# A change to a kernel

A Trainium2 kernel in raw Bass. Each change is traced through the code before it is run; then its result is given, and at the end why.

## The inputs

From the reference program:

~~~python
D_MODEL = 2048
BATCH = 1
SEQ = 256
DEPTH = 1
POOL_WINDOWS = (2, 4, 8, 16)
POOL_GROUPS = 4
POOL_WIDTH = D_MODEL // 2
POOL_GROUP_DIM = POOL_WIDTH // POOL_GROUPS
GLA_HEADS = 4
GLA_KEY_DIM = D_MODEL // 2
GLA_VALUE_DIM = D_MODEL
GLA_HEAD_K = GLA_KEY_DIM // GLA_HEADS
GLA_HEAD_V = GLA_VALUE_DIM // GLA_HEADS
GLA_GATE_RANK = 16
GLA_GATE_TAU = 16.0
GLA_CHUNK = 64
D_FF = -(-8 * D_MODEL // (3 * 256)) * 256
N_BRANCHES = 2
EPS = 1e-6
IN_SIZES = (POOL_WIDTH, GLA_KEY_DIM, GLA_KEY_DIM, GLA_VALUE_DIM, GLA_GATE_RANK, GLA_VALUE_DIM, N_BRANCHES * D_MODEL)
D_IN = sum(IN_SIZES)
DEPTH_2 = 2
MEM_TOKENS = 256
ROPE_THETA = 10000.0
Q_BLOCK = 128
MLA_HEADS = D_MODEL // 256
QK_NOPE_DIM = 128
QK_ROPE_DIM = 64
QK_HEAD_DIM = QK_NOPE_DIM + QK_ROPE_DIM
V_HEAD_DIM = 128
Q_LORA_RANK = D_MODEL // 4
KV_LORA_RANK = D_MODEL // 8
MLA_WIDTH = MLA_HEADS * V_HEAD_DIM
CONV_WIDTH = D_MODEL // 4
CONV_K = 3
MEM_HEADS = 4
MEM_HEAD_DIM = D_MODEL // 16
def setup_inputs(seed=0):
    out = dict(first_inputs(seed))
    for name, value in second_inputs(seed + 1).items():
        if name != "x":
            out[name + "_2"] = value
    return out
def setup_inputs(seed=0):
    import zlib
    import numpy as np
    out = dict(_drawn_inputs(seed))
    spreads = {}
    factors = {'b_branch_gates': 8.0,
     'q_norm_g_2': 8.0,
     'kv_norm_g_2': 8.0,
     'mem_norm_g_2': 8.0,
     'post_norm_g_2': 3.627}
    for name, (base, spread) in spreads.items():
        noise = np.random.default_rng([zlib.crc32(name.encode()), seed]).standard_normal(out[name].shape)
        drawn = base * np.exp(spread * noise) if base else spread * noise
        out[name] = __import__('jax').numpy.asarray(drawn.astype(out[name].dtype))
    for name, factor in factors.items():
        out[name] = (out[name] * factor).astype(out[name].dtype)
    return out
~~~

## The kernel

This version passes the check below. Parts that the changes do not touch are left out, as marked.

~~~python
from contextlib import ExitStack
import numpy as np
import concourse.bass as bass
from concourse import mybir
F32 = mybir.dt.float32
F32R = mybir.dt.float32r
I32 = mybir.dt.int32
ACT = mybir.ActivationFunctionType
ALU = mybir.AluOpType
AX = mybir.AxisListType
T = 256
DM = 2048
# ... lines 13 to 67 left out
def weight_groups(a):
# ... lines 69 to 109 left out
    for l in range(2):
# ... lines 111 to 113 left out
        def uq(j):
            add(f"uq{l}{j}", "qlT", w_q, 384 * j, 384, range(4), ev=("a", 2))
        def ukv(j):
# ... lines 117 to 140 left out
class Plan:
# ... lines 142 to 144 left out
        self.first, self.end, self.evac, self.slabs, self.slab_at = {}, {}, {}, [], []
        self.split, self.loaded = [], []
# ... lines 147 to 164 left out
        self.steps = n
        J = len(self.slabs)
        self.slot = [j % NSPLIT if j < J - NLAST // 2 else NSPLIT + j - (J - NLAST // 2) for j in range(J)]
    def ahead(self, step):
        if not step:
            return 0
        j = self.slab_at[min(step, self.steps) - 1]
# ... lines 172 to 180 left out
SQ = counted([*((f"h{h}", 2) for h in range(4)), ("wo0", 2), ("wo1", 2), ("wo2", 2), ("wo3", 2),
              ("r0", 8), *((f"d{c}", 2) for c in range(4)), ("r1", 8),
              *((f"{n}0", 2) for n in ("ql", "kv")), *((f"o0{c}", 2) for c in range(4)), ("r2", 8),
              *((f"{n}1", 2) for n in ("ql", "kv")), *((f"o1{c}", 2) for c in range(4))])
RS = counted([("x", 1), *((f"h{h}{i}", 1) for h in range(4) for i in range(2)), ("mem", 1), ("wo", 1), ("r0", 1),
              ("ffn", 1), ("r1", 1), ("ql0", 1), ("kv0", 1), ("lay0", 1), ("r2", 1), ("ql1", 1), ("kv1", 1),
              ("lay10", 1), ("lay11", 1)])
SC = {"wo": 2, "ffn": 4, "lay0": 6, "lay1": 8}
RP = counted([("tab", 21), *(x for l in range(2) for x in ((f"kv{l}", 7), *((f"uq{l}{j}", 6) for j in range(4))))])
BETWEEN = ("mv1", "mk1")
ADDS, TURNS = (4, 6, 8, 11), 9
MEM_FROM, MEM_LOADS, MEM_SPLITS = ("d30", "o00"), ((-16, -15, 6, 10), (4, 5, 14, 20)), ((1, 5, 12, 16), (8, 12, 20, 26))
# ... lines 193 to 202 stand in the diff
    def __init__(self, engine):
        self.engine, self.seen = engine, {}
    def wait_ge(self, sem, value):
        if self.seen.get(id(sem), 0) < value:
            self.seen[id(sem)] = value
            self.engine.wait_ge(sem, value)
class Memory:
    pass
def buffers(nc, ctx):
    m = Memory()
    base = 1152
    def at(name, shape, off, dt=F32):
        return nc.alloc_sbuf_tensor_at(name, shape, dt, offset=base + int(off * 1024))
    def halves(name, nk, off_h, off_l):
        return at(name + "h", [128, nk, T], off_h, F32R), at(name + "l", [128, nk, T], off_l, F32R)
    RA, RB, RC = 68, 100, 132
    m.pm = [ctx.enter_context(nc.psum_tensor(f"pm{i}", [128, 2, 512], F32)) for i in range(2)]
    m.pb = {i: ctx.enter_context(nc.psum_tensor(f"pb{i}", [128, 512], F32)) for i in (4, 5, 6, 7)}
# ... lines 221 to 273 left out
    m.MST = [at("mst0", [128, 2, 512], 188), at("mst1", [128, 2, 512], RC + 44)]
    m.memA = [halves("memA0", 8, RA, RA + 16), halves("memA1", 8, RA + 8, 208)]
    m.memB = [halves("memB0", 8, RC + 44, RC + 60), halves("memB1", 8, RC + 52, RC + 68)]
    m.memS = [[at(f"memS{n}{i}", [128, 4, T], o) for i, o in enumerate((first, 4.5))] for n, first in ((0, 196), (1, 208))]
    m.facc = at("facc", [128, 2, DM], RC + 16)
    m.FST = [at(f"fst{i}", [128, 2, 512], RC + 32 + 4 * i) for i in range(2)]
    m.fT = [halves("fT0", 12, RA, RA + 12), halves("fT1", 12, RC + 40, RC + 52)]
# ... lines 281 to 285 left out
    m.yT = halves("yT", 16, RA, RA + 16)
    m.qlT = halves("qlT", 4, RA + 8, RA + 24)
    m.kvT = halves("kvT", 2, RA + 6, RA + 22)
    m.qT = [halves(f"qT{i}", 2, RC + 16 + 4 * i, RC + 18 + 4 * i) for i in range(2)]
    m.qTr = [halves(f"qTr{i}", 1, RC + 24 + 2 * i, RC + 25 + 2 * i) for i in range(2)]
    m.kT = [halves(f"kT{i}", 2, RC + 28 + 4 * i, RC + 30 + 4 * i) for i in range(2)]
    m.qmT = halves("qmT", 4, RC + 28, RC + 32)
    m.mkS = halves("mkS", 4, RC + 36, RC + 40)
    m.vt = at("vt", [128, 2, 8, 128], RC + 36)
    m.gates = [at(f"gt{i}", [128, 2, 512], RC + 44 + 4 * i) for i in range(4)]
# ... lines 296 to 301 stand in the diff
    m.rtmp = [at(f"rt{i}", [128, 2, 2, 32], 220 + 0.5 * i) for i in range(4)]
    m.cosT = at("cosT", [128, 2, 32], 222)
    m.sinT = at("sinT", [128, 2, 32], 222.25)
    m.invf = at("invf", [128, 32], 222.5)
    m.posi = at("posi", [128, 2], 222.625, I32)
    m.WO2 = at("WO2", [128, 2, DM], RC + 16)
    m.BC3 = at("BC3", [128, DM], RC + 36)
    m.uT = [at(f"uT{l}", [128, 4, T], 200 + 8 * l) for l in range(2)]
    m.cT = [at(f"cT{l}", [128, 4, T], 204 + 8 * l) for l in range(2)]
    m.acts = {"hT": m.hT, "paT": m.paT, "mixT": m.mixT, "memT": m.memT, "x2T": m.x2T, "fT0": m.fT[0], "fT1": m.fT[1],
              "xT3": m.xT3, "qlT": m.qlT, "kvT": m.kvT, "yT": m.yT}
# ... lines 313 to 316 left out
    m.neg_half, m.pf, m.ones, m.first = stat(2), stat(2), stat(1), stat(1)
# ... lines 318 to 345 left out
def piece(k):
    return next(i for i, (_, end) in enumerate(PIECES) if k < end)
def ready(p, act, k, layer):
    if act in ("hT", "x2T", "xT3"):
        n = {"hT": 0, "x2T": 0, "xT3": 16 * (layer + 1)}[act]
        return ("hT_l" if act == "hT" else "xt_l"), n + k + 1
    if act in ("paT", "oT"):
        return act + "_l", k + 1
    if act == "mixT":
        return "mix_l", k // 2 + 1
    if act in ("memT", "memA", "memB"):
        return "mem_l", k // 4 + 1 if act == "memT" else {"memA": 4, "memB": 20}[act] + k + 1
    if act in ("qlT", "kvT"):
        return act[:2] + "_l", (4 if act == "qlT" else 2) * layer + k + 1
# ... lines 360 to 366 stand in the diff
    x_in = a["x"].rearrange("b (h p) d -> p (b h) d", p=128)
    def load(j):
        g, kts, _ = p.slabs[j]
        r = m.raw[j % NRAW][:, 0:len(kts) * g.n].rearrange("p (k n) -> p k n", n=g.n)
        o = 0
        for ap, n in g.cols:
            if j >= NRAW:
                w.wait_ge(s["lo"], p.split[j - NRAW])
            e.dma_start(r[:, :, o:o + n], ap[kts[0] * 128:(kts[-1] + 1) * 128, :].rearrange("(k p) n -> p k n", p=128)
                        ).then_inc(s[f"raw{j % NRAW}"], 16)
            o += n
    def load_x(i):
        k = slice(*PIECES[i])
        e.dma_start(m.xT[:, k, :], a["xT"][:, k, :]).then_inc(s[f"d_t{i}"], 16)
    def spread(dst, src):
        e.dma_start(dst[:, :], src.broadcast_to([128, DM])).then_inc(s["d_bc"], 16)
    def memory_again(n):
        for c in range(4):
# ... lines 385 to 391 stand in the diff
                w.wait_ge(s["f_l"], 22)
            e.dma_start(m.memS[n][c % 2][:, :, :], a["memT"][:, 4 * c:4 * c + 4, :]).then_inc(s[f"d_m{c}"], 16)
    def across(src, sem, at0, waits):
        for a in range(4):
            for r in range(4):
                if r % 2 == 0:
                    yield at0 + 2 * a + r // 2
# ... lines 399 to 402 left out
    def background():
# ... lines 404 to 433 left out
        w.wait_ge(s["mm"], p.end["ya3"])
# ... lines 435 to 441 left out
        for c in range(4):
            yield 483 + 3 * c
            w.wait_ge(s["mm"], p.end["yb3"])
# ... lines 445 to 450 left out
        w.wait_ge(s["mm"], p.end["mv0"])
        spread(m.BC2, a["norm_ffn_post"])
        yield from memory_again(0)
        for l in range(2):
            yield p.first[f"ql{l}"] + ROUNDS[5][2] + 2
            w.wait_ge(s["pv"], 12 * l + 12)
# ... lines 457 to 465 left out
    bg = background()
    due = next(bg)
    step = 0
    for j in range(NRAW, len(p.slabs)):
        while p.ahead(step) < j - NRAW:
            step += 1
        while due < step:
            due = next(bg, p.steps)
        load(j)
    while due < p.steps:
        due = next(bg, p.steps)
# ... lines 477 to 521 left out
def tensor_program(nc, s, m, p):
    e = nc.tensor
    w = Waits(e)
    pb, ident = m.pb, m.ident
    bank = {}
# ... lines 527 to 529 left out
    def turn(b, j, src):
        w.wait_ge(s["d_id"], 16)
        for half in range(2):
            o = j * T + half * 128
            ins = e.transpose(pb[b][:, o:o + 128], src[half], ident[:, :])
        return ins
    def turn_pair(b, src, f0):
        for j in range(2):
            ins = turn(b, j, [src[:, half, (f0 + j) * 128:(f0 + j + 1) * 128] for half in range(2)])
        return ins
    def row_sums(at0, src, sem, value, done, stat):
# ... lines 541 to 544 left out
        for half in range(2):
            ins = e.matmul(pb[5][:, half:half + 1], src[:, half * 128:half * 128 + 128], m.ones, start=True, stop=True)
        ins.then_inc(s[done], 1)
        bank[5] = ("st_v", RS[stat])
    def pool(c):
        for i in range(2):
# ... lines 551 to 555 left out
            for f in range(2):
# ... lines 557 to 559 left out
                ins = e.matmul(pb[4 + i][:, o + 128:o + T], late, win[:, 1, 128:T], start=False, stop=True,
                               skip_group_check=True)
            ins.then_inc(s["pool_m"], 1)
        for i in range(2):
# ... lines 564 to 567 left out
            for f in range(2):
                o, cols = pb[4 + i][:, f * T:(f + 1) * T], slice(f * 128, (f + 1) * 128)
                for h in range(2):
# ... lines 571 to 573 left out
                    ins = e.matmul(o, wh[:, cols], dl, start=False, stop=(h == 1))
# ... lines 575 to 587 left out
    def head(h):
        V, E = m.HV[h], m.E
        at0 = p.end[f"v{h}"]
# ... lines 591 to 594 left out
        for half in range(2):
            for ft in range(2):
                c0, o = h * 256 + ft * 128, half * 256 + ft * 128
                ins = e.matmul(pb[4][:, o:o + 128], m.la[:, half, c0:c0 + 128], m.cM[:, half * 128:half * 128 + 128],
                               start=True, stop=True)
        ins.then_inc(s["sc_m"], 1)
        bank[4] = ("g_c", 2 * h + 1)
        for i in range(2):
# ... lines 603 to 605 left out
            for j in range(4):
                for ft in range(2):
                    ins = e.matmul(pb[4 + i][:, j * 128:j * 128 + 128], E[:, 4 * i + j, 0, ft, :], E[:, 4 * i + j, 1, ft, :],
                                   start=(ft == 0), stop=(ft == 1))
            ins.then_inc(s["lev_m"], 1)
# ... lines 611 to 614 left out
        for half, of in ((0, ((0, 0),)), (1, ((2, 0), (1, 1)))):
            for i, (block, rows) in enumerate(of):
                for n, (x, y) in enumerate(((0, 0), (0, 1), (1, 0))):
                    ins = e.matmul(pb[4 + half][:, :], m.ATS[x][:, block, :], V[y][:, rows, :], start=(i == 0 and n == 0),
                                   stop=(block < 2 and n == 2))
            ins.then_inc(s["av_m"], 1)
        bank[4], bank[5] = ("on_d", 2 * h + 1), ("on_d", 2 * h + 2)
# ... lines 622 to 629 left out
    def mk_turns(l):
        for i in range(2):
# ... lines 632 to 634 left out
            turn_pair(6 + i, m.MST[l], 2 * i).then_inc(s["mk_t"], 1)
# ... lines 636 to 644 left out
    def lat_turns(l, name, n, at0):
        S = m.S2[S2_OF[name]]
# ... lines 647 to 654 left out
    def attention(l, r, which):
        idx = 2 * (6 * l + r)
        if which == 0:
# ... lines 658 to 660 left out
            if r < 2:
# ... lines 662 to 664 left out
                for ln in range(2):
                    h = 2 * r + ln
                    for qh in range(2):
# ... lines 668 to 670 left out
                        ins = e.matmul(o, m.qmT[1][:, h, qs], m.mkS[0][:, h, :], start=False, stop=True)
                    ins.then_inc(s["sc"], 1)
            else:
# ... lines 674 to 676 left out
                w.wait_ge(s["ev_d"], p.evac[f"ukv{l}{r - 2}"])
                (qh_, ql_), (kh_, kl_) = m.qT[j], m.kT[j]
                for ln in range(2):
                    for qh in range(2):
                        o, qs = pb[4 + ln][:, qh * T:qh * T + T], slice(qh * 128, qh * 128 + 128)
# ... lines 682 to 685 left out
                        ins = e.matmul(o, m.qTr[j][ln][:, 0, qs], m.kpeT[1][:, 0, :], start=False, stop=True)
                    ins.then_inc(s["sc"], 1)
        if which == 1:
            for ln in range(2):
                free(6 + ln)
                w.wait_ge(s["ex"], 2 * (idx + ln) + 2)
                for kk in range(2):
                    ins = turn(6 + ln, kk, [m.P[ln][:, qh, kk * 128:kk * 128 + 128] for qh in range(2)])
                ins.then_inc(s["pt_t"], 1)
                bank[6 + ln] = ("pt_c", idx + ln + 1)
        if which == 2:
            for ln in range(2):
                h = 2 * r + ln if r < 2 else 2 * (r - 2) + ln
                w.wait_ge(s["pt_c"], idx + ln + 1)
                for qh in range(2):
                    for kk in range(2):
                        v = m.mv[l][:, kk, h * 128:h * 128 + 128] if r < 2 else m.vt[:, kk, h, :]
                        ins = e.matmul(pb[4 + ln][:, qh * 128:qh * 128 + 128], m.PT[ln][:, kk, qh * 128:qh * 128 + 128], v,
# ... lines 704 to 715 stand in the diff
        w.wait_ge(s["ev_a"], p.evac[f"uq{l}{j}"])
        for f in range(2):
            ins = turn(6, f, [S[:, half, f * 192:f * 192 + 128] for half in range(2)])
        ins.then_inc(s["uq_t"], 1)
        bank[6] = ("uq_l", 4 * l + j + 1)
    def uqr_turn(l, j):
        free(7)
        w.wait_ge(s["rp"], RP[f"uq{l}{j}"])
        turn(7, 0, [m.rope_o[:, half, :] for half in range(2)]).then_inc(s["uqr_t"], 1)
        bank[7] = ("uqr_l", 2 * (4 * l + j + 1))
    def layer(l):
        L = p.first[f"ql{l}"]
        yield from lat_turns(l, "ql", 2, L + 19)
        yield from lat_turns(l, "kv", 1, L + 39)
        yield L + 41
        free(7)
        w.wait_ge(s["rp"], RP[f"kv{l}"])
        turn(7, 0, [m.kpd[:, half, :] for half in range(2)]).then_inc(s["kp_t"], 1)
        bank[7] = ("kp_l", l + 1)
        for i in range(2):
            yield L + 50 + 2 * i
            free(6 + i)
            w.wait_ge(s["ev_a"], p.evac[f"qm{l}"])
            turn_pair(6 + i, m.S2[S2_OF["qm"]], 2 * i).then_inc(s["qm_t"], 1)
# ... lines 740 to 770 left out
        for i in range(2):
            yield L + 186 + i
            free(6 + i)
            w.wait_ge(s["ev_d"], p.evac[f"gb{l}_"])
            turn_pair(6 + i, m.gates[2], 2 * i).then_inc(s["gb_t"], 1)
            bank[6 + i] = ("gbm", 2 * l + i + 1)
    def background():
        yield from row_sums(20, m.xsum, "xrd", 5, "xss", "x")
        yield from pool(0)
        yield from pool(1)
        yield from decay()
        for h in range(4):
            yield from head(h)
        yield from mix_turns()
        yield from row_sums(522, m.msum, "mrd", 5, "mss", "mem")
        yield from mk_turns(0)
        yield from residual_turns(0, [p.end["wo3"] + 21 + i for i in range(8)])
        for l in range(2):
            yield from residual_turns(l + 1, [p.first[BETWEEN[l]] + TURNS + 2 * i for i in range(8)])
            if l:
                yield from mk_turns(1)
            yield from layer(l)
    w.wait_ge(s["warm"], 1)
    for _ in range(9):
        e.matmul(pb[4][:, :], m.warm[:, 0:128], m.warm[:, :], start=True, stop=True)
    bg = background()
    due = next(bg)
    n = 0
    for i, g in enumerate(p.groups):
# ... lines 800 to 803 left out
        for k in g.kts:
            while due <= n:
                due = next(bg, p.steps)
            j = p.slab_at[n]
            h, l = m.wh[p.slot[j]], m.wl[p.slot[j]]
            if k == g.kts[0] and i >= 2:
                before = p.groups[i - 2]
# ... lines 811 to 826 left out
            at0 = (n - p.slabs[j][2]) * g.n
            c = slice(at0, at0 + g.n)
            first, last = k == g.kts[0], k == g.kts[-1]
            if g.swap:
# ... lines 831 to 834 left out
                ins = e.matmul(o, hs, al[:, kk, :], start=False, stop=last)
            elif n == 0:
                for x, y, sem in ((ah, h, "hi"), (al, h, "hT_l"), (ah, l, "lo")):
                    w.wait_ge(s[sem], 1)
                    for half in range(2):
                        ins = e.matmul(acc[:, half, :], x[:, 0, half * 128:half * 128 + 128], y[:, c], start=(sem == "hi"),
                                       stop=False)
            elif g.name.startswith("ukv"):
# ... lines 843 to 848 left out
                for half in range(2):
# ... lines 850 to 852 left out
                    ins = e.matmul(o, al[:, kk, t], h[:, c], start=False, stop=last, skip_group_check=True)
            else:
                for half in range(1 if g.name == LAST else 2):
# ... lines 856 to 859 left out
                    ins = e.matmul(o, al[:, kk, t], h[:, c], start=False, stop=last)
            if g.name != LAST:
                ins.then_inc(s["mm"], 1)
            elif last:
                ins.then_inc(s["half"], 1)
            n += 1
    while due < p.steps:
        due = next(bg, p.steps)
    g = p.g[LAST]
    acc = m.pm[p.groups.index(g) % 2]
    for i, k in enumerate(g.kts):
# ... lines 871 to 875 left out
        e.matmul(acc[:, 1, :], al[:, k, 128:T], h[:, c], start=False, stop=(k == g.kts[-1])).then_inc(s["mm"], 1)
def scalar_program(nc, s, m, xT, lead, p):
# ... lines 878 to 885 left out
    e.activation(m.first, m.ones, ACT.Copy).then_inc(s["sq0"], 1)
# ... lines 887 to 894 left out
    def view(b, n=2):
        return m.pb[b][:, 0:n * T].rearrange("p (n t) -> p n t", t=T)
    def heads_copied(h):
# ... lines 898 to 900 left out
        e.activation(m.HQ[h][:, :, :, :].rearrange("p h f (a t) -> p f h a t", a=4),
                     m.across[:, :, 0:2, :, :].rearrange("p a f h t -> p f h a t"), ACT.Copy).then_inc(s["qk_c"], 1)
        for half in range(2):
            e.activation(m.HK[h][:, 1 - half, :, :].rearrange("p f (a t) -> p f a t", a=4),
                         m.across[:, :, 2:4, half, :].rearrange("p a f t -> p f a t"), ACT.Copy).then_inc(s["qk_c"], 1)
# ... lines 906 to 911 left out
    def high_gain(b, dst, k0, gname, g0, sem):
        w.wait_ge(s["d_gain"], 16)
        for j in range(2):
            e.activation(dst[:, k0 + j, :], view(b)[:, j, :], ACT.Copy, scale=m.gcol(gname, g0 + j)).then_inc(s[sem], 1)
    def taken(i, name, dst, func=ACT.Copy, scale=None, n=512):
        acc = m.pm[p.groups.index(p.g[name]) % 2]
        w.wait_ge(s["mm"], p.end[name])
# ... lines 919 to 921 left out
    def out_squares(name, key, c):
        acc = m.pm[p.groups.index(p.g[name]) % 2]
        w.wait_ge(s["mm"], p.end[name])
        for half in range(2):
            squares(acc[:, half, :], m.ssq[key][:, half * 4 + c:half * 4 + c + 1])
    def out_last(name, dst):
        acc = m.pm[p.groups.index(p.g[name]) % 2]
        for half in range(2):
            e.activation(dst[:, half, part(3)], acc[:, half, :], ACT.Copy).then_inc(s["ev_a"], 1)
    def attention(l, r, which):
        idx = 2 * (6 * l + r)
        if which == 0:
            for ln in range(2):
# ... lines 935 to 957 stand in the diff
        taken(0, f"uq{l}{j}", m.S2[S2_OF[key]], scale=f"ql{l}", n=384)
    def uq_copy(l, j):
        w.wait_ge(s["uq_t"], 4 * l + j + 1)
        if j >= 2:
            w.wait_ge(s["sc"], 12 * l + 2 * j + 2)
        e.activation(m.qT[j % 2][0][:, :, :], view(6), ACT.Copy).then_inc(s["uq_c"], 1)
    def uqr_copy(l, j):
        w.wait_ge(s["uqr_t"], 4 * l + j + 1)
        if j >= 2:
            w.wait_ge(s["sc"], 12 * l + 2 * j + 2)
        for ln in range(2):
            rows = slice(64 * ln, 64 * ln + 64)
            e.activation(m.qTr[j % 2][ln][rows, 0, :], m.pb[7][rows, 0:T], ACT.Copy).then_inc(s["uqr_c"], 1)
    def ukv_taken(l, j):
        name = f"ukv{l}{j}"
        acc = m.pm[p.groups.index(p.g[name]) % 2]
        w.wait_ge(s["mm"], p.end[name])
        w.wait_ge(s["sc"], 12 * l + 4)
        w.wait_ge(s["pv"], 12 * l + 4)
        if j >= 2:
            w.wait_ge(s["sc"], 12 * l + 2 * j + 2)
        e.activation(m.vt[:, :, 2 * j:2 * j + 2, :], acc[:, 1, :].rearrange("p (a h d) -> p a h d", a=2, h=2), ACT.Copy
# ... lines 980 to 982 left out
    def gate_taken(l, g):
        w.wait_ge(s["rstd"], RS[f"r{l + 1}"])
        if l:
            w.wait_ge(s["ys"], 24)
            w.wait_ge(s["gb_t"], 2)
            w.wait_ge(s["mk_t"], 4)
        taken(0, f"gt{l}{g}", m.gates[g], ACT.Silu, f"r{l + 1}")
    def memory_high(n, c):
        yield p.first[MEM_FROM[n]] + MEM_SPLITS[n][c]
        if n:
            w.wait_ge(s["ys"], 24)
            w.wait_ge(s["gb_t"], 2)
        else:
            w.wait_ge(s["mm"], p.end["d23"])
# ... lines 997 to 1000 left out
    def residual_high(r, i, b, gname, over):
        w.wait_ge(s["xt_t"], 8 * r + i + 1)
        w.wait_ge(s["mm"], p.end[over])
# ... lines 1004 to 1008 left out
    def layer(l):
        L = p.first[f"ql{l}"]
# ... lines 1011 to 1019 left out
        if l:
            for i in range(2):
                yield L + 10 + 2 * i
                w.wait_ge(s["mem_l"], 36)
                w.wait_ge(s["mk_t"], 2 + i + 1)
                e.activation(m.mkT[1][:, 2 * i:2 * i + 2, :], view(6 + i), ACT.Copy).then_inc(s["mk_c"], 1)
# ... lines 1026 to 1028 left out
        if l:
            w.wait_ge(s["u_t"], 2)
            w.wait_ge(s["uq_t"], 4)
        taken(0, f"ql{l}", m.S2[0], scale=f"r{r}")
        for half in range(2):
            w.wait_ge(s["ev_a"], p.evac[f"ql{l}"])
            squares(m.S2[0][:, half, :], m.ssq[f"ql{l}"][:, half:half + 1])
        for i in range(2):
            yield L + 20 + i
            w.wait_ge(s["ql_t"], 2 * l + i + 1)
# ... lines 1039 to 1041 left out
        for half in range(2):
            w.wait_ge(s["ev_a"], p.evac[f"kv{l}"])
            squares(m.S2[1][:, half, 0:256], m.ssq[f"kv{l}"][:, half:half + 1])
        yield L + 37
        w.wait_ge(s["rstd"], RS[f"kv{l}"])
# ... lines 1047 to 1050 left out
        w.wait_ge(s["kv_t"], l + 1)
# ... lines 1052 to 1144 left out
    def background():
# ... lines 1146 to 1184 left out
        for h in range(4):
# ... lines 1186 to 1205 left out
            G = m.pb[4][:, :].rearrange("p (h f t) -> p h f t", h=2, f=2)
# ... lines 1207 to 1228 left out
            e.activation(m.ATS[0][:, :, :], m.AT[:, :, :], ACT.Copy).then_inc(s["a_h"], 1)
# ... lines 1230 to 1233 left out
        for c in range(4):
            for br in range(2):
                yield p.end[f"g{'ab'[br]}{c}"] + 2
                G = m.ring[2 * (c % 2) + br]
# ... lines 1238 to 1242 left out
            for i in range(2):
# ... lines 1244 to 1249 left out
                e.activation(m.mixT[0][:, 4 * c + 2 * i:4 * c + 2 * i + 2, :],
                             view(6 + i) if c == 3 else m.turned[:, 2 * i:2 * i + 2, :], ACT.Copy).then_inc(s["mix_h"], 1)
# ... lines 1252 to 1258 left out
        for c in range(4):
            yield 500 + 2 * c
            w.wait_ge(s["mm"], p.end["gb3"])
            w.wait_ge(s[f"d_m{c}"], 16)
            e.activation(m.memT[0][:, 4 * c:4 * c + 4, :], m.memR[c][:, :, :], ACT.Copy).then_inc(s["mem_h"], 1)
# ... lines 1264 to 1276 left out
        for i in range(2):
            yield p.end["mk0"] + 3 + 2 * i
            w.wait_ge(s["mk_t"], i + 1)
            e.activation(m.mkT[0][:, 2 * i:2 * i + 2, :], view(6 + i), ACT.Copy).then_inc(s["mk_c"], 1)
# ... lines 1281 to 1285 left out
        for q, (c0, n) in enumerate(PARTS):
            for c in range(c0, c0 + n):
                yield p.end[f"fg{c}"]
                w.wait_ge(s["rstd"], RS["r0"])
                if c >= 2:
                    w.wait_ge(s["f_t"], c - 1)
                taken(0, f"fg{c}", m.FST[c % 2], ACT.Silu, "r0")
                for i in range(2):
                    yield p.end[f"fu{c}"] + 10 + i
                    k = 4 * (c - c0) + 2 * i
                    w.wait_ge(s["mm"], p.end["mv0"] if q < 2 else p.end[f"d{q - 2}3"])
                    w.wait_ge(s["sq"], SQ["r0"])
                    w.wait_ge(s["f_t"], c + 1)
                    e.activation(m.fT[q % 2][0][:, k:k + 2, :], m.turned[:, 2 * i:2 * i + 2, :], ACT.Copy
                                 ).then_inc(s["f_h"], 1)
            if q == 1:
                for c in range(4):
                    yield p.end[f"d0{c}"]
                    acc = m.pm[p.groups.index(p.g[f"d0{c}"]) % 2]
                    w.wait_ge(s["mm"], p.end[f"d0{c}"])
                    w.wait_ge(s["xr"], 8)
                    e.activation(m.facc[:, :, part(c)], acc[:, :, :], ACT.Copy).then_inc(s["ev_a"], 1)
        for c in range(4):
            yield from memory_high(0, c)
            yield p.end[f"d3{c}"] + (c < 3)
            w.wait_ge(s["ev_d"], p.evac[f"d3{c}"])
            for half in range(2):
# ... lines 1313 to 1326 stand in the diff
            w.wait_ge(s["mm"], p.end["gb1_"])
        elif j >= NSPLIT:
            w.wait_ge(s["mm"], p.slab_end(j - NSPLIT))
        if g.swap:
            e.activation(six(h, len(kts)), once(r, len(kts)), ACT.Copy).then_inc(s["hi"], 1)
        elif g.gain is None:
            n = len(kts) * g.n
            e.activation(h[:, 0:n], r[:, 0:n], ACT.Copy).then_inc(s["hi"], 1)
        else:
            for i, k in enumerate(kts):
                c = slice(i * g.n, (i + 1) * g.n)
                e.activation(h[:, c], r[:, c], ACT.Copy, scale=m.gcol(g.gain, k)).then_inc(s["hi"], 1)
    while due <= p.steps:
        due = next(bg, p.steps + 1)
def vector_program(nc, s, m, p):
# ... lines 1342 to 1344 left out
    def view(b, n=2):
        return m.pb[b][:, 0:n * T].rearrange("p (n t) -> p n t", t=T)
    def turn(src, at0, sem, written, value):
        yield at0
        w.wait_ge(s[written], value)
        for row in range(4):
            of = src[32 * row:32 * row + 32, :, :].rearrange("p h (k r c) -> p h k r c", r=4, c=32)
            for r in range(4):
                if r % 2 == 0:
                    yield at0 + 2 * row + r // 2
                to = m.turned[32 * r:32 * r + 32, :, :].rearrange("p k (h a t) -> p h k a t", h=2, a=4)
                ins = e.transpose(to[:, :, :, row, :], of[:, :, :, r, :])
        ins.then_inc(s[sem], 1)
# ... lines 1358 to 1360 left out
    def low_across(h):
        w.wait_ge(s["d_gain"], 16)
        for k in range(4):
            w.wait_ge(s["oT_h"], 4 * h + k + 1)
            for half in range(2):
                hi, lo = (x[:, k, half * 128:half * 128 + 128].rearrange("p (a t) -> p a t", a=4) for x in m.oT[h])
                ins = e.scalar_tensor_tensor(lo, m.across[:, :, k, half, :], m.gcol("gla", k), hi.bitcast(F32), ALU.mult,
                                             ALU.subtract)
            ins.then_inc(s["oT_l"], 1)
    def low_turned(i, dst, k0, after, value, sem):
        w.wait_ge(s[after], value)
        e.tensor_tensor(dst[1][:, k0:k0 + 2, :], m.turned[:, 2 * i:2 * i + 2, :], dst[0][:, k0:k0 + 2, :].bitcast(F32),
                        ALU.subtract).then_inc(s[sem], 1)
    def low(b, dst, k0, n, after, value, sem):
        w.wait_ge(s[after], value)
        e.tensor_tensor(dst[1][:, k0:k0 + n, :], view(b, n), dst[0][:, k0:k0 + n, :].bitcast(F32), ALU.subtract
                        ).then_inc(s[sem], 1)
    def low_gain(b, dst, k0, gname, g0, after, value, sem):
        w.wait_ge(s["d_gain"], 16)
        w.wait_ge(s[after], value)
        for j in range(2):
            e.scalar_tensor_tensor(dst[1][:, k0 + j, :], view(b)[:, j, :], m.gcol(gname, g0 + j),
                                   dst[0][:, k0 + j, :].bitcast(F32), ALU.mult, ALU.subtract).then_inc(s[sem], 1)
# ... lines 1384 to 1408 left out
    def token_variance(name, sem):
        w.wait_ge(s[sem], 1)
        e.tensor_scalar(m.var[name], m.pb[5][:, 0:2], 1.0 / DM, EPS, ALU.mult, ALU.add).then_inc(s["st_v"], 1)
# ... lines 1412 to 1445 left out
    def residual(l, tag, src, before):
        r, F = l + 1, p.first[BETWEEN[l]]
        for c in range(4):
# ... lines 1449 to 1453 left out
            w.wait_ge(s[before[0]], before[1])
# ... lines 1455 to 1462 left out
    def memory_low(n, c):
        yield p.first[MEM_FROM[n]] + MEM_SPLITS[n][c] + 1
        piece = (m.memA, m.memB)[n][c // 2]
        if n:
            w.wait_ge(s["u_t"], 2)
            w.wait_ge(s["uq_t"], 4)
# ... lines 1469 to 1475 left out
    def rope(src, dst, heads, first):
# ... lines 1477 to 1483 left out
        w.wait_ge(s["rp"], first)
# ... lines 1485 to 1488 left out
        w.wait_ge(s["rp"], first + 2)
        e.tensor_tensor(d1, v[0], v[1], ALU.subtract).then_inc(s["rp"], 1)
        w.wait_ge(s["rp"], first + 4)
        e.tensor_tensor(d2, v[2], v[3], ALU.add).then_inc(s["rp"], 1)
    def rope_tables():
        n = [0]
        def step(fn, *args):
# ... lines 1496 to 1499 left out
        an, q, qh, r = (m.rtmp[i][:, 0, :, :] for i in range(4))
        ql, mk = m.rtmp[0][:, 1, :, :], m.rtmp[1][:, 1, :, :]
# ... lines 1502 to 1524 left out
        step(e.tensor_scalar, r, r, pi, -pi, ALU.min, ALU.max)
    def attention(l, r, which):
        idx = 2 * (6 * l + r)
        scale = 128.0 ** -0.5 if r < 2 else 192.0 ** -0.5
        for ln in range(2):
            n = idx + ln
            mx, nb, ls, rl = m.lane[ln]
            if which == 0:
                w.wait_ge(s["sc"], n + 1)
                e.tensor_reduce(mx, m.pb[4 + ln][:, :].rearrange("p (a k) -> p a k", a=2), AX.X, ALU.max
                                ).then_inc(s["mx"], 1)
                w.wait_ge(s["mx"], 2 * n + 1)
                e.tensor_scalar(nb, mx, -scale, None, ALU.mult).then_inc(s["mx"], 1)
            if which == 1:
                w.wait_ge(s["ex"], 2 * n + 2)
                e.reciprocal(rl, ls).then_inc(s["rl"], 1)
            if which == 2:
                w.wait_ge(s["pt_t"], n + 1)
                e.tensor_copy(m.PT[ln][:, :, :], m.pb[6 + ln][:, :].rearrange("p (k t) -> p k t", k=2)
                              ).then_inc(s["pt_c"], 1)
            if which == 3:
                h = 2 * r + ln if r < 2 else 2 * (r - 2) + ln
                g = 3 if r < 2 else h // 4
# ... lines 1548 to 1560 stand in the diff
        for ln in range(2):
            rows, other = slice(64 * ln, 64 * ln + 64), slice(64 - 64 * ln, 128 - 64 * ln)
            q = m.qTr[j % 2][ln]
            w.wait_ge(s["uqr_c"], 2 * (4 * l + j) + ln + 1)
            e.tensor_tensor(q[other, 0, :], m.pb[7][rows, 0:T], q[rows, 0, :].bitcast(F32), ALU.subtract
                            ).then_inc(s["uqr_l"], 1)
    def uq_rope(l, j):
        S = m.S2[S2_OF[f"uq{j}"]][:, :, 0:384].rearrange("p a (h d) -> p a h d", h=2)
        O = m.rope_o[:, :, :].rearrange("p a (h d) -> p a h d", h=2)
        w.wait_ge(s["ev_a"], p.evac[f"uq{l}{j}"])
        if l or j:
            w.wait_ge(s["uqr_t"], 4 * l + j)
        rope((S[:, :, :, 128:160], S[:, :, :, 160:192]), (O[:, :, :, 0:32], O[:, :, :, 32:64]), 2, RP[f"uq{l}{j}"] - 6)
    def layer(l):
        L = p.first[f"ql{l}"]
        yield p.end[f"ql{l}"]
        variance(f"ql{l}", 512, SQ[f"ql{l}"], False)
        for i in range(2):
            yield L + 20 + i
            low_gain(6 + i, m.qlT, 2 * i, f"q{l}", 2 * i, "ql_h", 4 * l + 2 * i + 2, "ql_l")
        yield p.end[f"kv{l}"]
        variance(f"kv{l}", 256, SQ[f"kv{l}"], False)
        kp = m.S2[1][:, :, 256:320].rearrange("p h (o d) -> p h o d", o=1)
        kd = m.kpd[:, :, 0:64].rearrange("p h (o d) -> p h o d", o=1)
        w.wait_ge(s["ev_a"], p.evac[f"kv{l}"])
        if l:
            w.wait_ge(s["sc"], 12)
        rope((kp[:, :, :, 0:32], kp[:, :, :, 32:64]), (kd[:, :, :, 0:32], kd[:, :, :, 32:64]), 1, RP[f"kv{l}"] - 7)
        w.wait_ge(s["rp"], RP[f"kv{l}"] - 1)
# ... lines 1590 to 1600 left out
        for r in range(6):
# ... lines 1602 to 1619 left out
            if r == 5:
                yield p.end[f"xi{l}"]
                acc = banks(f"xi{l}")
                w.wait_ge(s["mm"], p.end[f"xi{l}"])
                w.wait_ge(s["ev_a"], p.evac[f"gc{l}"])
# ... lines 1625 to 1634 left out
            if 1 <= r <= 4:
# ... lines 1636 to 1638 left out
                e.tensor_tensor(k[1][:, :, :], acc[:, 0, :].rearrange("p (n t) -> p n t", n=2), k[0][:, :, :].bitcast(F32),
                                ALU.subtract).then_inc(s["ev_d"], 1)
# ... lines 1641 to 1643 left out
        for ft in range(4):
# ... lines 1645 to 1652 left out
            before, after = (strided(m.uT[l], ft * T + o, (d, 2), (1, 127)) for o, d in ((1, 127), (0, 129)))
# ... lines 1654 to 1701 left out
    def head(h):
        at0 = p.end[f"v{h}"]
        E, AT, G = m.E, m.AT, m.G
# ... lines 1705 to 1713 left out
        for n, (l, mm) in enumerate(WORKED):
# ... lines 1715 to 1726 left out
            if l != 6:
                to = strided(G, 256 + mm - 1, (257, 2), (2 * mm, 128 // mm), (0, mm))
# ... lines 1729 to 1734 left out
        for n, (l, mm) in enumerate(WORKED):
# ... lines 1736 to 1829 left out
    def background():
# ... lines 1831 to 1857 left out
        for c in range(4):
# ... lines 1859 to 1871 left out
            for br in range(2):
# ... lines 1873 to 1875 left out
                w.wait_ge(s["mm"], p.end[name])
# ... lines 1877 to 1892 left out
        for c in range(3):
            yield p.end[f"wo{c}"]
            scaled_out(f"wo{c}", m.WO, c, m.BC, 16, SQ[f"wo{c}"])
            if c == 1:
                for i in range(4):
                    yield 501 + 2 * i
                    w.wait_ge(s["mem_h"], i + 1)
                    e.tensor_tensor(m.memT[1][:, 4 * i:4 * i + 4, :], m.memR[i][:, :, :],
                                    m.memT[0][:, 4 * i:4 * i + 4, :].bitcast(F32), ALU.subtract).then_inc(s["mem_l"], 1)
# ... lines 1902 to 1920 left out
        for q, (c0, n) in enumerate(PARTS):
            for c in range(c0, c0 + n):
                yield p.end[f"fu{c}"]
                acc, S = banks(f"fu{c}"), m.FST[c % 2]
                w.wait_ge(s["mm"], p.end[f"fu{c}"])
# ... lines 1926 to 1933 left out
            for d in ((1,) if q == 2 else (2, 3) if q == 3 else ()):
                for c in range(4):
# ... lines 1936 to 1940 left out
                    w.wait_ge(s["mm"], p.end[name])
# ... lines 1942 to 1948 left out
                    if d == 3 and c < 3:
                        yield p.end[name] + 1
                        w.wait_ge(s["sq"], SQ[f"d{c}"])
                        w.wait_ge(s["d_bc"], 32)
                        for half in range(2):
                            e.tensor_tensor(m.facc[:, half, part(c)], m.facc[:, half, part(c)], m.BC2[:, part(c)], ALU.mult
                                            ).then_inc(s["fs_d"], 1)
        variance("ffn", DM, SQ["d3"])
        yield from residual(0, "ffn", m.facc, ("fs_d", 6))
        yield from layer(0)
# ... lines 1959 to 1972 stand in the diff
            e.tensor_tensor(six(l, len(kts)), once(r, len(kts)), six(h, len(kts)).bitcast(F32), ALU.subtract
                            ).then_inc(s["lo"], 1)
        elif g.gain is None:
            n = len(kts) * g.n
            e.tensor_tensor(l[:, 0:n], r[:, 0:n], h[:, 0:n].bitcast(F32), ALU.subtract).then_inc(s["lo"], 1)
        else:
            w.wait_ge(s["d_gain"], 16)
            for i, k in enumerate(kts):
                c = slice(i * g.n, (i + 1) * g.n)
                e.scalar_tensor_tensor(l[:, c], r[:, c], m.gcol(g.gain, k), h[:, c].bitcast(F32), ALU.mult, ALU.subtract
                                       ).then_inc(s["lo"], 1)
    while due <= p.steps:
        due = next(bg, p.steps + 1)
def build(nc, a, cst, cpool, gains, out):
    with ExitStack() as ctx:
# ... lines 1988 to 1997 left out
        def _(sync):
# ... lines 1999 to 2040 left out
~~~

## The check

Each version is built for the chip and then run in the instruction-level simulator with its race detector on. The run must end, and the outputs must be finite and agree with the reference within bounds. A version can fail by a data race, a semaphore race, a deadlock, NaN or inf, wrong values, a read of memory that it has not written, or a refusal by the build. The simulator fills memory that was never written with NaN and refuses most reads of bytes that still belong to an earlier tile.

## Change 1, to the kernel above

~~~diff
--- before.py
+++ after.py
@@ -193,10 +193,11 @@
 ROUNDS = ((56, 60, 63, 69), (70, 74, 77, 81), (96, 100, 103, 107), (118, 122, 125, 129), (140, 144, 147, 151),
           (158, 162, 165, 169))
 UQ_N, UQ_R = (71, 91, 113, 135), (79, 95, 117, 139)
-S2_OF = {"ql": 0, "kv": 1, "qm": 0, "uq0": 1, "uq1": 0, "uq2": 0, "uq3": 0, "gc": 0}
+RESULTS = ((1, 4, 12, 80, 100), (3, 4, 0, 128, 148), (4, 2, 4, 151, 164))
+S2_OF = {"ql": 0, "kv": 1, "qm": 0, "uq0": 0, "uq1": 0, "uq2": 0, "uq3": 0, "gc": 0}
 SEMAPHORES = """mm hi lo ev_a ev_d nh sq st_r st_v rstd scl sq0 warm xsq xrd xss msq mrd mss hT_h hT_l pool_m wp_h wp_l dT_h dT paT_h paT_l gu g_h la_m la_d la_a zq zo d_zq d_zo
 qk_c sc_m g_c sd sc_e e_m lev_m dg v_h at_d a_h av_m on_d oT_h oT_l sig mix_d mx_r mix_t mix_h mix_l mem_h mem_l rp rp_a xr xt_t
-xt_h xt_l mk_t mk_c f_t f_h f_l fs_d sc mx ex rl pt_t pt_c pv ys yt_t y_h y_l ql_t ql_h ql_l kv_t kv_h kv_l kp_t kp_c qm_t
+xt_h xt_l mk_t mk_c f_t f_h f_l fs_d sc mx ex rl pt_t pt_c pv ys yq yt_t y_h y_l ql_t ql_h ql_l kv_t kv_h kv_l kp_t kp_c qm_t
 qm_c qm_l mk_h mk_l kp_l uq_t uq_c uq_l uqr_t uqr_c uqr_l kv_s uk_c u_t u_c cv_d gb_t gbm c_h c_l half d_id d_t0 d_t1 d_t2 d_t3 d_t4 d_t5 d_t6 d_gain d_pm d_wp d_wgu d_bg
 d_cm d_bi0 d_bi1 d_bc d_pos d_m0 d_m1 d_m2 d_m3 d_x d_out""".split() + [f"raw{i}" for i in range(NRAW)]
 class Waits:
@@ -296,6 +297,8 @@
     m.S2 = [at(f"s2{i}", [128, 2, 512], RC + 60 + 4 * i) for i in range(2)]
     m.P = [at("P0", [128, 2, T], 4.5), at("P1", [128, 2, T], 6.5)]
     m.PT = [at("PT0", [128, 2, T], 8.5), at("PT1", [128, 2, T], 216)]
+    m.yS = at("yS", [128, 4, 2, 128], RC + 64)
+    m.yR = [at(f"yR{l}", [128, 4, T], (208, 200)[l]) for l in range(2)]
     m.kpeT = halves("kpeT", 1, 10.5, 218)
     m.kpd = at("kpd", [128, 2, 128], 218)
     m.rope_o = at("rope_o", [128, 2, 128], 219)
@@ -360,7 +363,7 @@
     if k in (8, 9, 10, 11):
         return "c_l", 2 * layer + (k - 8) // 2 + 1
     r, ln = ((k - 12) // 2, k % 2) if k >= 12 else (2 + k // 2, k % 2)
-    return "y_l", 12 * layer + 2 * r + ln + 1
+    return "y_l", 5 * layer + (r // 2 + 1 if r < 5 else 4 + ln)
 def sync_program(nc, s, m, a, cst, cpool, gains, out, p):
     e = nc.sync
     w = Waits(e)
@@ -385,7 +388,7 @@
             yield p.first[MEM_FROM[n]] + MEM_LOADS[n][c]
             if n:
                 w.wait_ge(s["mm"], p.end["mv1"])
-                w.wait_ge(s["yt_t"], 12)
+                w.wait_ge(s["y_l"], 5)
             if c >= 2:
                 w.wait_ge(s["mem_l"], 16 * n + 4 + 4 * (c - 1))
             elif n == 0 and c == 1:
@@ -704,12 +707,12 @@
                                        start=(kk == 0), stop=(kk == 1))
                 ins.then_inc(s["pv"], 1)
                 bank[4 + ln] = ("ys", 2 * (idx + ln) + 2)
-        if which == 3:
+        if which == 3 and r == 5:
             for ln in range(2):
                 free(6 + ln)
                 w.wait_ge(s["ys"], 2 * (idx + ln) + 2)
                 turn(6 + ln, 0, [m.P[ln][:, qh, 0:128] for qh in range(2)]).then_inc(s["yt_t"], 1)
-                bank[6 + ln] = ("y_l", idx + ln + 1)
+                bank[6 + ln] = ("y_l", 5 * l + 4 + ln)
     def uq_turn(l, j):
         S = m.S2[S2_OF[f"uq{j}"]]
         free(6)
@@ -935,23 +938,29 @@
                 nb, ls = m.lane[ln][1], m.lane[ln][2]
                 scale = 128.0 ** -0.5 if r < 2 else 192.0 ** -0.5
                 w.wait_ge(s["mx"], 2 * (idx + ln) + 2)
-                if idx:
-                    w.wait_ge(s["yt_t"], idx + ln - 1)
+                if r:
+                    w.wait_ge(s["pt_t"], idx + ln - 1)
+                else:
+                    w.wait_ge(s["yt_t"], 2 * l)
                 for qh in range(2):
                     e.activation(m.P[ln][:, qh, :], m.pb[4 + ln][:, qh * T:qh * T + T], ACT.Exp, bias=nb[:, qh:qh + 1],
                                  scale=scale, accum_out=ls[:, qh:qh + 1]).then_inc(s["ex"], 1)
-        if which == 1:
+        if which == 1 and r == 5:
             for ln in range(2):
-                k = 12 + 2 * r + ln if r < 2 else 2 * (r - 2) + ln
-                if k in (6, 7):
-                    w.wait_ge(s["mm"], p.end[f"ukv{l}3"])
-                w.wait_ge(s["yt_t"], idx + ln + 1)
-                e.activation(m.yT[0][:, k:k + 1, :], view(6 + ln, 1), ACT.Copy).then_inc(s["y_h"], 1)
+                w.wait_ge(s["mm"], p.end[f"ukv{l}3"])
+                w.wait_ge(s["yt_t"], 2 * l + ln + 1)
+                e.activation(m.yT[0][:, 6 + ln:7 + ln, :], view(6 + ln, 1), ACT.Copy).then_inc(s["y_h"], 1)
+    def results():
+        for l in range(2):
+            for u, (_, n, k0, _, split) in enumerate(RESULTS):
+                yield p.first[f"ql{l}"] + split
+                w.wait_ge(s["yq"], 3 * l + u + 1)
+                e.activation(m.yT[0][:, k0:k0 + n, :], m.yR[l][:, 0:n, :], ACT.Copy).then_inc(s["y_h"], 1)
     def uq_taken(l, j):
         key = f"uq{j}"
-        before = {"uq0": ("kv_t", l + 1), "uq1": ("qm_t", 2 * l + 2), "uq2": ("uq_t", 4 * l + 2),
+        before = {"uq0": ("qm_t", 2 * l + 2), "uq1": ("uq_t", 4 * l + 1), "uq2": ("uq_t", 4 * l + 2),
                   "uq3": ("uq_t", 4 * l + 3)}[key]
-        roped = {"uq0": f"kv{l}", "uq1": f"kv{l}", "uq2": f"uq{l}1", "uq3": f"uq{l}2"}[key]
+        roped = {"uq0": f"kv{l}", "uq1": f"uq{l}0", "uq2": f"uq{l}1", "uq3": f"uq{l}2"}[key]
         w.wait_ge(s["rstd"], RS[f"ql{l}"])
         w.wait_ge(s[before[0]], before[1])
         w.wait_ge(s["rp"], RP[roped])
@@ -1313,14 +1322,16 @@
                 squares(m.facc[:, half, part(c)], m.ssq["ffn"][:, half * 4 + c:half * 4 + c + 1])
         for l in range(2):
             yield from layer(l)
-    bg = background()
-    due = next(bg)
+    bg, side = background(), results()
+    due, due_side = next(bg), next(side)
     step = 0
     for j, (g, kts, _) in enumerate(p.slabs):
         while p.ahead(step) < j:
             step += 1
         while due < step:
             due = next(bg, p.steps + 1)
+        while due_side < step:
+            due_side = next(side, p.steps + 1)
         r, h = m.raw[j % NRAW], m.wh[p.slot[j]]
         w.wait_ge(s[f"raw{j % NRAW}"], p.loaded[j])
         if p.slot[j] >= NSPLIT:
@@ -1548,13 +1559,31 @@
                 w.wait_ge(s["pv"], n + 1)
                 w.wait_ge(s["rl"], n + 1)
                 w.wait_ge(s["ev_a"], p.evac[f"gt{l}{g}"])
+                w.wait_ge(s["kv_t"], l + 1)
+                w.wait_ge(s["yq"], 3 * l + r // 2)
                 for qh in range(2):
-                    e.scalar_tensor_tensor(m.P[ln][:, qh, 0:128], m.pb[4 + ln][:, qh * 128:qh * 128 + 128], rl[:, qh:qh + 1],
+                    y = m.P[ln][:, qh, 0:128] if r == 5 else m.yS[:, 2 * (r % 2) + ln, qh, :]
+                    e.scalar_tensor_tensor(y, m.pb[4 + ln][:, qh * 128:qh * 128 + 128], rl[:, qh:qh + 1],
                                            m.gates[g][:, qh, (h % 4) * 128:(h % 4) * 128 + 128], ALU.mult, ALU.mult
                                            ).then_inc(s["ys"], 1)
-            if which == 4:
-                k = 12 + 2 * r + ln if r < 2 else 2 * (r - 2) + ln
-                low(6 + ln, m.yT, k, 1, "y_h", n + 1, "y_l")
+            if which == 4 and r == 5:
+                low(6 + ln, m.yT, 6 + ln, 1, "y_h", 5 * l + 4 + ln, "y_l")
+    def results():
+        for l in range(2):
+            L = p.first[f"ql{l}"]
+            for u, (r, n, k0, at0, split) in enumerate(RESULTS):
+                for i in range(16):
+                    yield L + at0 + (i if n == 4 else i // 2)
+                    w.wait_ge(s["ys"], 4 * (6 * l + r + 1))
+                    w.wait_ge(s["y_l"], 5 * l + u)
+                    a, c = i // 4, i % 4
+                    to = m.yR[l][32 * c:32 * c + 32, 0:n, :].rearrange("p n (h a t) -> p n h a t", h=2, a=4)
+                    ins = e.transpose(to[:, :, :, a, :], m.yS[32 * a:32 * a + 32, 0:n, :, 32 * c:32 * c + 32])
+                ins.then_inc(s["yq"], 1)
+                yield L + split + 2
+                w.wait_ge(s["y_h"], 5 * l + u + 1)
+                e.tensor_tensor(m.yT[1][:, k0:k0 + n, :], m.yR[l][:, 0:n, :], m.yT[0][:, k0:k0 + n, :].bitcast(F32),
+                                ALU.subtract).then_inc(s["y_l"], 1)
     def uq_low(l, j):
         low(6, m.qT[j % 2], 0, 2, "uq_c", 4 * l + j + 1, "uq_l")
     def uqr_low(l, j):
@@ -1959,14 +1988,16 @@
         yield from residual(1, "lay0", m.WO2, ("ev_d", p.evac["o02"]))
         yield from layer(1)
         last_halves()
-    bg = background()
-    due = next(bg)
+    bg, side = background(), results()
+    due, due_side = next(bg), next(side)
     step = 0
     for j, (g, kts, _) in enumerate(p.slabs):
         while p.ahead(step) < j:
             step += 1
         while due < step:
             due = next(bg, p.steps + 1)
+        while due_side < step:
+            due_side = next(side, p.steps + 1)
         r, h, l = m.raw[j % NRAW], m.wh[p.slot[j]], m.wl[p.slot[j]]
         w.wait_ge(s["hi"], p.split[j])
         if g.swap:
~~~

### Trace

1. The hunks in order.
   - Constants: RESULTS holds (r, n, k0, at0, split) three times; S2_OF["uq0"] goes from 1 to 0; semaphore `yq` is added.
   - Buffers: `yS` [128,4,2,128] at RC+64 = 196 KiB, 4 KiB; `yR[l]` [128,4,256] at 208 and 200, 4 KiB each.
   - `ready`: y_l becomes 5 per layer.
   - Sync `memory_again`: `yt_t` ≥ 12 becomes `y_l` ≥ 5.
   - Tensor: the y turns remain only for r == 5; bank value is 5l+4+ln.
   - Scalar: the wait before Exp, the yT copies, `results()`, the `uq_taken` waits, a second generator.
   - Vector: the scaled output goes to yS or P, the low parts, `results()` with 16 transposes, a second generator.

2. Space. `m.S2` entry i sits at RC+60+4i, so S2[0] is 192..196 and S2[1] is 196..200. yS occupies 196..200, exactly S2[1]. yR[0] at 208..212 is uT[1] (200+8) and memS[1][0]; yR[1] at 200..204 is uT[0]. All are inside memory already used, so there is no growth.

3. Is S2[1] free when yS is written? Its users are kv and formerly uq0. The readers of kv are squares, the scaling in place, the kv turn (`kv_t`), and rope for kp. The writer of yS waits `kv_t` ≥ l+1. Rope runs on Vector itself, and `rope` ends with waits on `first + 2` and `first + 4`; the next line waits `rp` RP-1, covering the products that read S2[1]. Squares precede rstd kv; kvT scaling follows rstd. `kv_t` comes from a PE turn of S2[1] after its scaling. This closes provided the kv path is scaled as the lines show.

4. Layer 1: kv writes S2[1] while layer 0 transposes of yS may be unread? Vector's last yS read is u=2 of layer 0, signalled by `yq` 3. Scalar's `taken` for kv1 is among the left-out lines. Scalar's `results` waits `yq` ≥ 3 at first ql0+164, earlier in its stream than kv1, so Scalar has observed it. Closed by `w.wait_ge(s["yq"], 3 * l + u + 1)`.

5. yS rounds. r=0,1 are unit 0: slots 2*(r%2)+ln, giving 0..3 and k=12..15. r=2,3: slots 0..3, k=0..3. r=4: slots 0,1, k=4,5. RESULTS matches each: (1,4,12), (3,4,0), (4,2,4). Reuse: r=2 waits `yq` ≥ 3l+1, r=3 the same, r=4 waits 3l+2. r=5 waits `yq` ≥ 3l+2, and it writes P. r=0, l=1 waits yq 3. Slots are correct.

6. Schedule on Vector: would `yq` be produced before it is waited on, since both generators are one stream? Unit 0 transposes yield L+80..95; r=2's which 3 is at L+105 (103 + 2, with ROUNDS[2] = 96,100,103,107). Unit 1: L+128..143, and r=4's which 3 at 149 (147 + 2, with ROUNDS[4] = 140..151). Unit 2: n=2, 151+i//2 = 151..158. Its `ys` wait is 4*(r+1)=20, needing r=4's scale at L+149. The order of bg and side: `while due < step` runs bg completely, then side. For the same step bg goes first. If the step jumps over several values bg runs ahead of side: a jump from 95 or below past 105 would be needed to deadlock. A slab spans several steps, around 2 to 8. `ahead` uses slab indices. From 95 to 105 is 10 steps and from 143 to 149 is 6. The yield for which 3 is left out; it carries an offset of 2. The slack appears chosen for this.

7. The y_l wait in the transposes: `y_l` ≥ 5l+u. For u=1 at L+128 it needs y_l 1, made at L+82 (split 100 + 2 = 102). u=2 at 151 needs y_l 2, made at 148+2=150 by the same generator, before. For l=1, u=0 needs y_l 5: r=5 low parts of layer 0. Is y_l incremented in order? Layer 0: units give 1,2,3 (u=2 at L+166), then r=5 which 4 gives 4,5 after ROUNDS[5] = 158..169. Low for r=5 comes past 169; u=2's low is at 166. Bg and side interleave: bg's r=5 which 4 follows which 3 at about 169 and a PE turn, so a jump from below 166 would be needed for a swap.

8. y_h on Scalar: u=2 copy at split 164, r=5 copies after turns later than 169. `low(... "y_h", 5l+4+ln)` fits. Each engine orders its own compute increments. u=0's y_h wait is 1, u=1's 2, u=2's 3. All one producer, Scalar.

9. Transpose geometry: Vector transposes 32×32 blocks. Source for (a,c): partitions 32a..+32, [n, h, 32 columns c]. Destination partitions 32c, free p n h a t with T=256 = h*128 + a*32 + t, fixing a. This gives yR[d=32c+j, n, h*128+32a+t] = yS[32a+t, n, h, 32c+j], the true transpose. The existing `turn` uses the same multi-block operand form. Both are F32 in SBUF. The dims after fixing a are p,n,h,t against p,n,h,c: equal shapes.

10. Only the last of 16 transposes increments `yq`; Vector completes in FIFO order per the existing scheme, and the Trainium skill's PSUM page calls the queue strict FIFO, with engine-attached updates on completion. Readers of yR wait `yq`. The vector low part reads yR after `y_h`, which Scalar raised after `yq`: the completion reaches Vector through Scalar.

11. yR overlaps. yR[0] at 208..212 is memA1 low (208, 8 KiB) and memS[1][0]. memA1 is read by mv1 matmuls; for l=0 its transposes begin at first ql0+80. Are the memory matmuls for layer 1 (mv1/mk1) before ql0? BETWEEN = ("mv1","mk1") with residual l: mv1 is in residual(0), before layer 0. mk1 is before layer 1, using memB. memA1 is therefore read by mv1, ending before ql0. Ordering on Vector: the `ys` wait for r=1 follows pv matmuls, later on PE's in-order queue than mv1. Closed. memS[1][0] is loaded after `y_l` ≥ 5 in `memory_again`, so after yR[0]'s reads by the low part (y_l 3), and Scalar's read precedes y_h. Closed by the changed wait. But does that load begin after y_l 5 at a position Sync can reach? MEM_LOADS[1][0] is o00 + 4; slabs queued behind it need o00, whose k for y needs only y_l, made before. Loads ahead have been issued through NRAW; y_l 5 depends on PE steps before o00's later k, which were loaded. The old wait `yt_t` 12 sat just one Scalar and Vector hop earlier.

12. uT[1] at 208 is written in layer 1 only, while yR[1] at 200..204 is uT[0]. uT[0] is used by conv in layer 0 only, finished before layer 1's transposes on Vector. memA... `memS[0][0]` at 196..200 is S2[1]/yS: its use for memory_again(0) ends before ql0. cT[0] at 204 is untouched.

13. P reuse. Exp at round r waits `pt_t` ≥ idx+ln-1. idx=2(6l+r); previous round's lane pt_t is idx-2+ln+1 = idx+ln-1. Correct, since P is read only by turns. For r=0, l=1: `yt_t` ≥ 2, two r=5 turns of layer 0. For r=5 Vector writes P[ln][:, :, 0:128]; pv ≥ n+1 implies pt_t done. Exp's ls (accum) overwritten before reciprocal? Round r Exp waits `mx`, raised by a Vector compute instruction issued after the earlier reciprocal, so the increment covers that reciprocal too. Closed if which 1 precedes the next which 0: ROUNDS 60 < 70, yes.

14. PE banks 6,7: for r<5 bank stays ("pt_c", idx+ln+1), freed on that. For pb[4+ln], `ys` as before. Bank values for r=5: y_l 5l+4+ln. Low raises ln=0 to 5l+4. Correct.

15. S2[0] for uq0: qm's S2[0] is read by qm turns; `qm_t` ≥ 2l+2 covers both. qm turns are at L+50, 52; uq0 is taken after that. uq1 now waits `uq_t` 4l+1 and RP uq0. Do these arise before uq1 is evacuated? UQ_N = 71 and UQ_R = 79 for turns. Rope of uq0 on Vector follows `ev_a` uq0 and for l=1 `uqr_t` 4. uq1's evacuation time is left out; UQ_N[1] = 91, so it is about L+87..90, past 71. The PE turn of uq0 at 71 precedes it. No cycle shows.

16. `yT` destinations: yT at RA..RA+32. k=12..15 high sits at RA+12..16, low RA+28..32. qlT is RA+8..12 and RA+24..28, i.e. yT k=8..11. kvT is RA+6..8: k=6,7, guarded by `mm` ukv3. k=0..5 and 12..15 are outside both. But xT3 or others for the layer? Previously k=12 was written from L+about 70 with no mm wait either; now it is written at L+100. k=0..3 was formerly at r=2 (about 107), now 148. Later in each case. `ready` for c_l at 8..11 is unchanged. `ready` for k=12..15 gives r=0,1 → y_l 1; k=0..3: r=2,3 → 2; k=4,5: r=4 → 3; k=6,7 → 4+ln. Matches.

17. Forecast: every counted wait agrees with its producer. The riskiest new access is Vector writing yS over S2[1], closed by the `kv_t` and `yq` waits. The remaining risk is generator ordering in step jumps, and the left-out waits on `y_l` or `yt_t` in layer code. A pass is expected.

Verdict before the run: it passes the check (chance of passing: 73 in 100).

### Result

The version passed the check. It also gave the right result on a Trainium2 chip.

## Why change 1 passed

A near version failed with a data race:

~~~text
RaceCondition: Single-core race (core 0)
WRITE(yR0_215) without proper synchronization with prior op READ(yR0_215) which is DVE instruction #1531, but this WRITE is only synchronized with DVE instructions through #1530.
Prior Instruction I-20019 : DVE TensorTensor wait:S[y_h]>=2 out=[dt.float32r@yTl_182_set:[[4096, 128], [1, 1024]]] in=[dt.float32@yR0_215_set:[[1024, 128], [1, 1024]], dt.float32@yTh_181_set:[[4096, 128], [1, 1024]]] op=AluOpType.subtract  update:S[y_l]++1
Current Instruction I-20023 : DVE StreamTranspose wait:S[ys]>=20 out=[dt.float32@yR0_215_set:[[1024, 32], [128, 4], [1, 32]]] in=[dt.float32@yS_214_set:[[1024, 32], [128, 4], [1, 32]]] 
~~~

From that version to this one:

~~~diff
--- before.py
+++ after.py
@@ -1561,4 +1561,5 @@
                 w.wait_ge(s["ev_a"], p.evac[f"gt{l}{g}"])
                 w.wait_ge(s["kv_t"], l + 1)
+                w.wait_ge(s["yq"], 3 * l + r // 2)
                 for qh in range(2):
                     y = m.P[ln][:, qh, 0:128] if r == 5 else m.yS[:, 2 * (r % 2) + ln, qh, :]
@@ -1575,4 +1576,5 @@
                     yield L + at0 + (i if n == 4 else i // 2)
                     w.wait_ge(s["ys"], 4 * (6 * l + r + 1))
+                    w.wait_ge(s["y_l"], 5 * l + u)
                     a, c = i // 4, i % 4
                     to = m.yR[l][32 * c:32 * c + 32, 0:n, :].rearrange("p n (h a t) -> p n h a t", h=2, a=4)
~~~

The tightest place is the reuse of `yR[0]` between units 1 and 2 of layer 0. Unit 1's low part is yielded at `L + split + 2` = L+150 and reads `yR[0]`. Unit 2's first transpose is yielded at L+151 and writes the same tile.

Both run on Vector, and `ys` counts the scaled outputs, not the low part. What orders them is `w.wait_ge(s["y_l"], 5 * l + u)`. For l=0, u=2 it asks for 2, the count that unit 1's low part raises on completion.

The near version lacks that line. Its message names the pair: I-20019, `wait:S[y_h]>=2`, reads yR0 for unit 1. I-20023, `wait:S[ys]>=20`, is a transpose of unit 2, since 4*(4+1)=20. Vector was synchronized only through #1530, and the reader is #1531.

The rule is the checker's, shown by the message: an earlier place on the same engine's queue does not order this write after this read. The Trainium skill (VectorE page) measures stale same-engine reads after writes. It gives no measurement of a write after a read, so harm on a chip from the near version is not shown.

The other added line, `w.wait_ge(s["yq"], 3 * l + r // 2)`, waits for the count of the transposes that read `yS`: 1 for r=2 and 3, 2 for r=4. Its absence alone was not run.

The trace in hindsight. The forecast was right. Step 7 reached the deciding wait and matched its counts to their producers, but treated it as a deadlock question and never named the rewrite of `yR`. The last step ranked `yS` as riskiest; step 5 did close that reuse.

False in step 7: "made at L+82"; split 100 plus 2 is L+102. False in step 16: "k=0..3 was formerly at r=2"; `2 * (r - 2) + ln` gives k=0,1 at r=2 and k=2,3 at r=3.

Steps 6, 7 and 13 placed Vector's rounds by yields that are left out, and step 6 guessed the slab spans. Steps 3, 4, 12 and 15 also rested partly on left-out lines. The pass settles, for this build, the doubts about step jumps and left-out waits.

To carry over. When a staging tile is refilled unit after unit on the engine that also reads it, check that each refill waits, directly or through another engine, on a count raised by the last reader of the previous unit or by a later compute instruction of that engine (or follows an explicit drain); its input's count alone may not cover that reader.
